# A change to a kernel

A Trainium2 kernel in Tile for eight cores. Each change is traced through the code before it is run; then its result is given, and at the end why.

## The inputs

From the reference program:

~~~python
D_MODEL = 1024
BATCH = 1
SEQ = 1024
DEPTH = 2
LRU_WIDTH = D_MODEL
LRU_BLOCKS = 8
LRU_BLOCK = LRU_WIDTH // LRU_BLOCKS
CONV_WIDTH = 4
LRU_C = 8.0
HEAD_DIM = 64
N_Q_HEADS = D_MODEL // HEAD_DIM
N_KV_HEADS = 2
GQA_GROUP = N_Q_HEADS // N_KV_HEADS
ATTN_WIDTH = N_Q_HEADS * HEAD_DIM
KV_WIDTH = N_KV_HEADS * HEAD_DIM
WINDOW = 128
REL_BUCKETS = 32
REL_MAX_DIST = 128
CHUNK = 128
GMLP_WIDTH = 2 * D_MODEL
GMLP_GROUPS = 8
GMLP_GROUP_DIM = GMLP_WIDTH // GMLP_GROUPS
EPS = 1e-6
N_EVEN = (DEPTH + 1) // 2
N_ODD = DEPTH // 2
IN_A_SPLITS = (LRU_WIDTH, LRU_WIDTH, ATTN_WIDTH, KV_WIDTH, KV_WIDTH, ATTN_WIDTH)
IN_A_WIDTH = sum(IN_A_SPLITS)
OUT_A_WIDTH = LRU_WIDTH + ATTN_WIDTH
IN_C_WIDTH = 3 * GMLP_WIDTH
kernel_name = "hybrid_rglru_swa_sink_chunked_gmlp"
~~~

The reference program's inputs, by name, type and shape, before any split over the cores:

~~~text
x: bfloat16 [1, 1024, 1024]
norm_a: bfloat16 [1, 1024]
w_in_a: bfloat16 [1, 1024, 4352]
conv_w: bfloat16 [1, 4, 1024]
conv_b: bfloat16 [1, 1024]
gate_a_w: bfloat16 [1, 8, 128, 128]
gate_a_b: bfloat16 [1, 1024]
gate_x_w: bfloat16 [1, 8, 128, 128]
gate_x_b: bfloat16 [1, 1024]
lru_lambda: bfloat16 [1, 1024]
q_norm_g: bfloat16 [1, 64]
k_norm_g: bfloat16 [1, 64]
sinks: bfloat16 [1, 16]
w_out_a: bfloat16 [1, 2048, 1024]
rel_bias: bfloat16 [32, 16]
norm_c: bfloat16 [1, 1024]
w_in_c: bfloat16 [1, 1024, 6144]
ln_v_g: bfloat16 [1, 2048]
ln_v_b: bfloat16 [1, 2048]
spatial_w: bfloat16 [1, 8, 128, 128]
spatial_b: bfloat16 [1, 8, 128]
w_out_c: bfloat16 [1, 2048, 1024]
~~~

## The kernel

This version passes the check below.

~~~python
import math
import numpy as np
import ml_dtypes
from concourse import mybir
import concourse.bass as bass
from concourse.replica_groups import get_cc_xor_peer_info
BF = mybir.dt.bfloat16
F32 = mybir.dt.float32
ALU = mybir.AluOpType
ACT = mybir.ActivationFunctionType
AX = mybir.AxisListType
EPS = 1e-6
GROUPS = [list(range(8))]
EIGHT = ("core_a", "core_b", "hbm")
def input_shard_spec():
    return {
        "conv_w": (None, None, EIGHT),
        "conv_b": (None, EIGHT),
        "gate_a_w": (None, EIGHT, None, None),
        "gate_a_b": (None, EIGHT),
        "gate_x_w": (None, EIGHT, None, None),
        "gate_x_b": (None, EIGHT),
        "lru_lambda": (None, EIGHT),
    }
def _tables():
    ident = np.eye(128, dtype=np.float32)
    anti = ident[::-1]
    causal = np.triu(np.ones((128, 128), np.float32))
    consts = np.concatenate([ident, anti, causal], 1)
    w = np.arange(384)
    dist = 255 - w
    ok = (dist >= 0) & (dist < 128)
    d = np.where(ok, dist, 0)
    df = np.maximum(d, 1).astype(np.float32)
    large = 16 + (np.log(df / np.float32(16)) / np.float32(math.log(8.0)) * 16).astype(np.int32)
    bucket = np.where(d < 16, d, np.minimum(large, 31))
    hot = np.zeros((33, 384), np.float32)
    hot[bucket[ok], w[ok]] = 1.0
    hot[32, ~ok] = 1.0
    first = np.zeros((8, 1), np.float32)
    first[0] = -1e9
    return consts.astype(ml_dtypes.bfloat16), hot.astype(ml_dtypes.bfloat16), first
def kernel(tc, ins, outs):
    nc = tc.nc
    out = outs[0]
    ins = {k: v[:] for k, v in ins.items()}
    consts_np, hot_np, first_np = _tables()
    consts_d = nc.inline_tensor(consts_np, name="tab_consts")
    hot_d = nc.inline_tensor(hot_np, name="tab_hot")
    first_d = nc.inline_tensor(first_np, name="tab_first")
    pid = nc.sync.partition_id()
    V, S, T, P = nc.vector, nc.scalar, nc.tensor, nc.gpsimd
    with tc.sbuf_pool(name="per", bufs=1) as per:
        def st(shape, dt, name):
            return per.tile(shape, dt, name=name)
        stream = []
        DATA = mybir.DependencyInfo(mybir.DependencyClass.Sync, mybir.DependencyReason.DATA)
        def load(dst, src, after=None):
            i = nc.sync.dma_start(out=dst, in_=src)
            if len(stream) >= 4:
                tc.add_manual_dep(i.ins, stream[-4].ins.name, DATA, reason="throttle")
            if after is not None:
                tc.add_manual_dep(i.ins, after.ins.name, DATA, reason="behind the gather")
            stream.append(i)
        E = mybir.EngineType
        man = tc.manual_schedule(engines={E.PE, E.DVE, E.Activation, E.Pool, E.SP})
        man.__enter__()
        x_own = st([128, 1024], BF, "x_own")
        xr = ins["x"][0]
        load(x_own[:], xr[bass.ds(pid * 128, 128), :])
        woa = [per.tile([128, 2, 1024], BF, name=f"woa{i}", tag=f"woa{i}") for i in range(8)]
        late = [2, 10, 3, 11]
        def wslot(name, i):
            return per.tile([128, 8, 512], BF, name=name, tag=f"wic{i}")
        wts = st([128, 8, 128], BF, "wts")
        bst = st([128, 8], F32, "bst")
        ncg = st([128, 8], F32, "ncg")
        ident = st([128, 384], BF, "ident")
        recvL = st([128, 8, 128], BF, "recvL")
        recvA = st([128, 8, 128], BF, "recvA")
        I128 = ident[:, 0:128]
        J128 = ident[:, 128:256]
        causT = ident[:, 256:384]
        S.dma_start(out=ident[:], in_=consts_d[:])
        pool_a_cm = tc.sbuf_pool(name="pa", bufs=1)
        pa = pool_a_cm.__enter__()
        ps_cm = tc.psum_pool(name="psa", bufs=1)
        ps = ps_cm.__enter__()
        def at(shape, dt, name, bufs=1, tag=None):
            return pa.tile(shape, dt, name=name, bufs=bufs, tag=tag or name)
        def bank(dt=F32):
            return ps.tile([128, 512 if dt == F32 else 1024], dt, name="s", tag="s", bufs=4)
        def wide():
            return ps.tile([128, 1024], F32, name="w", tag="w", bufs=2)
        hT = at([128, 8, 8, 128], BF, "hT")
        recvG = at([128, 8, 128], BF, "recvG")
        coll = tc.collective(replica_groups=GROUPS, shared_outs=[hT[:], recvL[:], recvG[:]], sems=6, stream="a")
        cc = coll.__enter__()
        w_in = ins["w_in_a"][0].rearrange("(k p) n -> p k n", p=128)
        wkv = at([128, 8, 256], BF, "wkv")
        for q in range(2):
            load(wkv[:, q * 4:q * 4 + 4, :], w_in[:, q * 4:q * 4 + 4, 3072:3328])
        x_prev = at([128, 1024], BF, "x_prev", 1, "xp")
        load(x_prev[:], xr[bass.ds(((pid + 7) % 8) * 128, 128), :])
        pm = at([128, 1], F32, "pm")
        nc.sync.dma_start(out=pm[:], in_=first_d[bass.ds(pid, 1), :].broadcast_to([128, 1]))
        wq = [wslot("wq0", 8), wslot("wq1", 0)]
        wa = at([128, 3, 8, 128], BF, "wa")
        def load_q(n, parts):
            for q in parts:
                load(wq[n][:, 2 * q:2 * q + 2], w_in[:, 2 * q:2 * q + 2, 2048 + n * 512:2560 + n * 512])
        def load_a(i, off, after=None):
            load(wa[:, i], w_in[:, :, bass.ds(pid * 128 + off, 128)], after)
        load_q(0, [0, 1, 2, 3])
        prm = at([128, 24], BF, "prm")
        S.dma_start(out=prm[:, 0:8], in_=ins["norm_a"][0].rearrange("(k p) -> p k", p=128))
        relb = at([33, 16], BF, "relb")
        hot = at([33, 384], BF, "hot")
        V.memset(relb[32:33, :], -1e9)
        S.dma_start(out=relb[0:32, :], in_=ins["rel_bias"])
        S.dma_start(out=hot[:], in_=hot_d[:])
        gw = at([128, 256], BF, "gw")
        S.dma_start(out=gw[:, 0:128], in_=ins["gate_a_w"][0, 0])
        S.dma_start(out=gw[:, 128:256], in_=ins["gate_x_w"][0, 0])
        S.dma_start(out=prm[:, 16:20], in_=ins["conv_w"][0].rearrange("w p -> p w"))
        gqk = at([128, 2, 64], BF, "gqk")
        P.dma_start(out=gqk[:, 0], in_=ins["q_norm_g"].broadcast_to([128, 64]))
        P.dma_start(out=gqk[:, 1], in_=ins["k_norm_g"].broadcast_to([128, 64]))
        for i, nm in enumerate(["conv_b", "gate_a_b", "gate_x_b", "lru_lambda"]):
            P.dma_start(out=prm[:, 20 + i:21 + i], in_=ins[nm].rearrange("o p -> p o"))
        prf = at([128, 8], F32, "prf")
        epst = st([128, 3], F32, "epst")
        V.memset(epst[:, 2:3], -0.5)
        six = st([128, 1], F32, "six")
        V.memset(six[:], 1.0 / 16)
        V.memset(epst[:, 0:1], EPS)
        V.memset(epst[:, 1:2], 64 * EPS)
        V.tensor_scalar(prf[:], prm[:, 0:8], 32.0, None, ALU.mult)
        pf = bank()
        T.matmul(pf[0:16, 0:384], lhsT=relb[:], rhs=hot[:], start=True, stop=True)
        fb = at([16, 384], BF, "fb")
        V.tensor_copy(fb[:], pf[0:16, 0:384])
        fd = nc.dram_tensor("bias_rows", [16, 384], BF)
        warm = wide()
        for i in range(6):
            T.matmul(warm[:, 0:384], lhsT=I128, rhs=ident[:], start=True, stop=True)
        def norm_stats(x, both):
            sq = at([128, 1024], BF, "sq", 1, "t2k")
            ssx = at([128, 2], F32, "ssx", 2)
            rsx = at([128, 1], F32, "rsx", 2)
            S.activation(sq[:, 0:512], x[:, 0:512], ACT.Square, accum_out=ssx[:, 0:1])
            if both:
                V.scalar_tensor_tensor(sq[:, 512:1024], x[:, 512:1024], 1.0, x[:, 512:1024], ALU.mult, ALU.mult, accum_out=ssx[:, 1:2])
            else:
                S.activation(sq[:, 512:1024], x[:, 512:1024], ACT.Square, accum_out=ssx[:, 1:2])
            return ssx, rsx
        def norm_pow(ssx, rsx):
            V.scalar_tensor_tensor(rsx[:], ssx[:, 0:1], 1024 * EPS, ssx[:, 1:2], ALU.add, ALU.add)
            P.tensor_tensor(rsx[:], rsx[:], epst[:, 2:3], ALU.pow)
        def norm_diag(rsx):
            rsl = at([128, 1], F32, "rsl", 2)
            dgx = at([128, 2, 128], BF, "dgx", 2)
            rhi = at([128, 1], BF, "rhi", 2)
            V.tensor_copy(rhi[:], rsx[:])
            V.tensor_scalar(dgx[:, 0, :], I128, rsx[:], None, ALU.mult)
            V.tensor_tensor(rsl[:], rsx[:], rhi[:], ALU.subtract)
            V.tensor_scalar(dgx[:, 1, :], I128, rsl[:], None, ALU.mult)
            return dgx
        def norm_mm(x, dgx, pt, q, n):
            for k in range(n):
                kk = q * n + k
                for c in range(2):
                    T.matmul(pt[:, k, :], lhsT=x[:, kk * 128:(kk + 1) * 128], rhs=dgx[:, c, :], start=(k == 0 and c == 0), stop=(k == n - 1 and c == 1))
        def norm_lo(hi, lo, pts):
            for kk in range(8):
                V.scalar_tensor_tensor(lo[:, kk, :], pts[kk], prf[:, kk:kk + 1], hi[:, kk, :], ALU.mult, ALU.subtract)
        hi_o = at([128, 8, 128], BF, "hi_o")
        lo_o = at([128, 8, 128], BF, "lo_o")
        hi_p = at([128, 8, 128], BF, "hi_p", 1, "xap")
        lo_p = at([128, 8, 128], BF, "lo_p", 1, "xbp")
        so = norm_stats(x_own, True)
        norm_pow(*so)
        sp = norm_stats(x_prev, False)
        dgo = norm_diag(so[1])
        pto = [bank()[:, 0:256].rearrange("p (k t) -> p k t", k=2) for _ in range(4)]
        for q in range(4):
            norm_mm(x_own, dgo, pto[q], q, 2)
            ks = slice(2 * q, 2 * q + 2)
            last_hi = V.tensor_tensor(hi_o[:, ks, :], pto[q], prf[:, ks].unsqueeze(2).broadcast_to([128, 2, 128]), ALU.mult)
            sl = hT[:, ks, :, :]
            inc = cc.remote_dma_broadcast_einops(sl, hi_o[:, ks, :], remote_sem=cc.sems[q], repeat="R p k t -> S p k R t")
            cc.wait_inc(cc.sems[q], inc, acquire=[sl])
            if q == 0:
                norm_pow(*sp)
        def queries_mm(pq, n, h, c):
            for k in range(8):
                T.matmul(pq, lhsT=h[:, k, :], rhs=wq[n][:, k, :], start=(k == 0 and c == 0), stop=(k == 7 and c == 1))
        pq0 = wide()[:, 0:512]
        queries_mm(pq0, 0, hi_o, 0)
        dgp = norm_diag(sp[1])
        ptp = wide()[:].rearrange("p (q k t) -> p q k t", q=2, k=4)
        for q in range(2):
            norm_mm(x_prev, dgp, ptp[:, q], q, 4)
        norm_lo(hi_o, lo_o, [pto[kk // 2][:, kk % 2] for kk in range(8)])
        queries_mm(pq0, 0, lo_o, 1)
        for kk in range(8):
            S.activation(hi_p[:, kk, :], ptp[:, kk // 4, kk % 4], ACT.Copy, scale=prf[:, kk:kk + 1])
        norm_lo(hi_p, lo_p, [ptp[:, kk // 4, kk % 4] for kk in range(8)])
        h_own = (hi_o, lo_o)
        h_prev = (hi_p, lo_p)
        load_a(0, 0, last_hi)
        load_a(1, 1024)
        load_q(1, [0, 1, 2, 3])
        P.dma_start(out=fd[:], in_=fb[:])
        snk = at([128, 16], BF, "snk")
        P.dma_start(out=snk[:], in_=ins["sinks"][0:1, :].broadcast_to([128, 16]))
        P.dma_start(out=prm[:, 8:16], in_=ins["norm_c"][0].rearrange("(k p) -> p k", p=128))
        bsb = at([128, 8], BF, "bsb")
        wsn = at([128, 8, 128], BF, "wsn")
        bias = at([128, 16, 256], BF, "bias")
        fap = fd[:]
        for q in range(4):
            load(bias[:, 4 * q:4 * q + 4], bass.AP(fap.tensor, q * 4 * 384, [[1, 128], [384, 4], [1, 256]]))
        load_a(2, 3328)
        def bias_mask(q):
            V.tensor_scalar(bias[:, 4 * q:4 * q + 4, 0:128], bias[:, 4 * q:4 * q + 4, 0:128], pm[:], None, ALU.add)
        w_oa = ins["w_out_a"][0].rearrange("(k p) n -> p k n", p=128)
        w_ic = ins["w_in_c"][0].rearrange("(k p) n -> p k n", p=128)
        w_oc = ins["w_out_c"][0].rearrange("(k p) n -> p k n", p=128)
        for i in range(8):
            for q in range(2):
                load(woa[i][:, q], w_oa[:, 2 * i + q])
        wic = {}
        def load_c(n):
            if n not in late:
                t = wslot(f"wic{n}", n)
                wic[n] = [t[:, 0:4, :], t[:, 4:8, :]]
            for q in range(4):
                load(wic[n][q // 2][:, (q % 2) * 2:(q % 2) * 2 + 2], w_ic[:, 2 * q:2 * q + 2, n * 512:(n + 1) * 512])
        prl = at([128, 16], F32, "prl")
        s2 = at([128, 1], F32, "s2")
        ns2 = at([128, 1], F32, "ns2")
        l1 = at([128, 1], F32, "l1")
        l2 = at([128, 1], F32, "l2")
        hba = at([128, 2], F32, "hba")
        gf = at([128, 64], F32, "gf")
        nsnk = at([128, 16], F32, "nsnk")
        snkf = at([128, 16], F32, "snkf")
        dg = at([128, 4, 128], BF, "dg")
        def derive_1():
            V.tensor_copy(prl[:, 12:16], prm[:, 20:24])
            V.scalar_tensor_tensor(gf[:], gqk[:, 0], 8.0, gqk[:, 1], ALU.mult, ALU.mult)
            lam = prl[:, 15:16]
            V.tensor_scalar(l1[:], lam, -1.0, None, ALU.mult)
            V.tensor_tensor(l2[:], l1[:], lam, ALU.min)
            V.tensor_scalar(hba[:], prl[:, 13:15], 0.5, None, ALU.mult)
            S.activation(l2[:], l2[:], ACT.Exp)
            S.activation(l2[:], l2[:], ACT.Ln, bias=1.0)
        def derive_2():
            V.scalar_tensor_tensor(s2[:], l1[:], 0.0, l2[:], ALU.max, ALU.add)
            V.tensor_scalar(ns2[:], s2[:], -8.0, None, ALU.mult)
            V.tensor_scalar(s2[:], s2[:], -4.0, None, ALU.mult)
            V.tensor_copy(prl[:, 0:12], prm[:, 8:20])
            V.tensor_scalar(nsnk[:], snk[:], -1.0, None, ALU.mult)
            V.tensor_copy(snkf[:], snk[:])
            V.tensor_copy(ncg[:], prl[:, 0:8])
            for k in range(4):
                V.tensor_scalar(dg[:, k, :], I128, prl[:, 8 + k:9 + k], None, ALU.mult)
        kT = at([128, 2, 2, 256], BF, "kT")
        vt = at([128, 2, 2, 72], BF, "vt")
        V.memset(vt[:, :, :, 64:65], 2.0)
        def norm_sq(src, heads):
            w = heads * 64
            sqk = at([128, 512], F32, "sqk", 1, "t2k")
            S.activation(sqk[:, 0:w], src, ACT.Square)
            return sqk
        def norm_red(sqk, heads):
            w = heads * 64
            ss = at([128, 8], F32, "ss", 2)
            V.tensor_reduce(ss[:, 0:heads], sqk[:, 0:w].rearrange("p (a b) -> p a b", a=heads), AX.X, ALU.add)
            V.tensor_scalar(ss[:, 0:heads], ss[:, 0:heads], 64 * EPS, None, ALU.add)
            P.tensor_tensor(ss[:, 0:heads], ss[:, 0:heads], epst[:, 2:3].broadcast_to([128, heads]), ALU.pow)
            return ss[:, 0:heads].unsqueeze(2).broadcast_to([128, heads, 64])
        def inv_norm(src, heads):
            return norm_red(norm_sq(src, heads), heads)
        def keys_mm(h):
            hi, lo = h
            pk = bank()
            for k in range(8):
                T.matmul(pk[:, 0:256], lhsT=hi[:, k, :], rhs=wkv[:, k, :], start=(k == 0), stop=False)
            for k in range(8):
                T.matmul(pk[:, 0:128], lhsT=lo[:, k, :], rhs=wkv[:, k, 0:128], start=False, stop=(k == 7))
            return pk
        def keys_norm(pk, slot):
            rs = inv_norm(pk[:, 0:128], 2)
            S.copy(vt[:, slot, :, 0:64], pk[:, 128:256].rearrange("p (g d) -> p g d", g=2))
            k32 = at([128, 2, 64], F32, "k32", 2)
            kg = at([128, 2, 64], F32, "kg", 2)
            khl = at([128, 2, 2, 2, 64], BF, "khl", 2)
            V.tensor_tensor(kg[:], pk[:, 0:128].rearrange("p (g d) -> p g d", g=2), gf[:].unsqueeze(1).broadcast_to([128, 2, 64]), ALU.mult)
            V.tensor_tensor(k32[:], kg[:], rs, ALU.mult)
            V.tensor_copy(khl[:, :, 0, :, :], k32[:].unsqueeze(2).broadcast_to([128, 2, 2, 64]))
            V.tensor_tensor(khl[:, :, 1, :, :], k32[:].unsqueeze(2).broadcast_to([128, 2, 2, 64]), khl[:, :, 0, :, :], ALU.subtract)
            return khl
        def keys_t(khl, slot):
            pt = bank(BF)
            for g in range(2):
                for c in range(2):
                    T.transpose(pt[:, (g * 2 + c) * 128:(g * 2 + c + 1) * 128], khl[:, g, c].rearrange("p a b -> p (a b)"), I128)
            V.tensor_copy(kT[:, :, :, slot * 128:(slot + 1) * 128], pt[:, 0:512].rearrange("p (g c t) -> p g c t", g=2, c=2))
        qT = [at([128, 8, 128], BF, f"qT{n}") for n in range(2)]
        def queries_scale(pq, rs):
            q32 = at([128, 8, 64], F32, "q32", 1)
            V.tensor_tensor(q32[:], pq.rearrange("p (h d) -> p h d", h=8), rs, ALU.mult)
            return q32
        def queries_split(q32):
            qhl = at([128, 8, 2, 64], BF, "qhl", 1)
            V.tensor_copy(qhl[:, :, 0, :], q32[:])
            V.tensor_tensor(qhl[:, :, 1, :], q32[:], qhl[:, :, 0, :], ALU.subtract)
            return qhl
        def queries_t(n, qhl):
            pt = bank(BF)
            for h in range(8):
                T.transpose(pt[:, h * 128:(h + 1) * 128], qhl[:, h].rearrange("p a b -> p (a b)"), I128)
            V.tensor_copy(qT[n][:].rearrange("p h t -> p (h t)"), pt[:])
        def scores(g):
            sc = wide()
            sv = sc[:].rearrange("p (h j) -> p h j", h=4)
            kg = g // 2
            for b in range(2):
                T.matmul(sv[:, 2 * b:2 * b + 2, :], lhsT=J128, rhs=bias[:, 4 * g + 2 * b:4 * g + 2 * b + 2, :], start=True, stop=False)
                for h in range(2):
                    hd = 4 * g + 2 * b + h
                    for c in range(2):
                        T.matmul(sv[:, 2 * b + h, :], lhsT=qT[hd // 8][:, hd % 8, :], rhs=kT[:, kg, c, :], start=False, stop=(h == 1 and c == 1))
            return sv
        def softmax(g, sv):
            mx = at([128, 4], F32, "mx", 2)
            es = at([128, 4], F32, "es", 2)
            pe = at([128, 4, 256], BF, "pe", 2)
            hs = slice(4 * g, 4 * g + 4)
            V.tensor_reduce(mx[:], sv, AX.X, ALU.max)
            V.scalar_tensor_tensor(mx[:], mx[:], -1.0, nsnk[:, hs], ALU.mult, ALU.min)
            P.tensor_tensor(es[:], mx[:], snkf[:, hs], ALU.add)
            for h in range(4):
                S.activation(pe[:, h, :], sv[:, h, :], ACT.Exp, bias=mx[:, h:h + 1])
            S.activation(es[:], es[:], ACT.Exp)
            return pe, es
        def probs_t(g, pe, on_act=False):
            pp = bank(BF)
            for h in range(4):
                for c in range(2):
                    T.transpose(pp[:, (h * 2 + c) * 128:(h * 2 + c + 1) * 128], pe[:, h, c * 128:(c + 1) * 128], I128)
            pT = at([128, 4, 2, 128], BF, "pT", 2)
            (S.copy if on_act else V.tensor_copy)(pT[:].rearrange("p h c q -> p (h c q)"), pp[:])
            return pT
        def values(g, pT, es):
            kg = g // 2
            po = bank()
            for h in range(4):
                for c in range(2):
                    T.matmul(po[:, h * 72:h * 72 + 65], lhsT=pT[:, h, c, :], rhs=vt[:, c, kg, 0:65], start=(c == 0), stop=(c == 1))
            pov = po[:, 0:288].rearrange("p (h d) -> p h d", h=4)
            rd = at([128, 4], F32, "rd", 2)
            V.scalar_tensor_tensor(rd[:], es[:], 2.0, pov[:, :, 64], ALU.mult, ALU.add)
            V.reciprocal(rd[:], rd[:])
            V.tensor_tensor(yb[:, g * 256:(g + 1) * 256].rearrange("p (h d) -> p h d", h=4), pov[:, :, 0:64], rd[:].unsqueeze(2).broadcast_to([128, 4, 64]), ALU.mult)
        zaT = at([128, 3 + 1024], BF, "zaT")
        V.memset(zaT[:, 0:3], 0.0)
        xa = at([128, 1024], BF, "xa")
        sg = at([128, 1024], BF, "sg")
        ti = at([128, 1024], F32, "ti")
        aa = at([128, 1024], F32, "aa")
        a2 = at([128, 1024], F32, "a2")
        hbuf = a2
        def zmat(m, hh):
            p = bank()
            for k in range(8):
                T.matmul(p[:], lhsT=wa[:, m, k, :], rhs=hT[:, k, hh * 4:hh * 4 + 4, :], start=(k == 0), stop=(k == 7))
            return p
        def gate_t(p):
            tg = at([128, 512], F32, "tg", 1)
            S.activation(tg[:], p[:], ACT.Tanh, scale=0.5)
            return tg
        def gate_m(p, tg, hh, dst):
            V.scalar_tensor_tensor(dst[:, hh * 512:(hh + 1) * 512], tg[:], 1.0, p[:], ALU.add, ALU.mult)
        def gate(p, hh, dst):
            gate_m(p, gate_t(p), hh, dst)
        def lru_in(hh):
            sl = slice(hh * 512, (hh + 1) * 512)
            pxa = bank()
            for k in range(4):
                T.matmul(pxa[:], lhsT=dg[:, k, :], rhs=zaT[:, hh * 512 + k:hh * 512 + k + 512], start=(k == 0), stop=(k == 3))
            S.activation(xa[:, sl], pxa[:], ACT.Identity, bias=prl[:, 12:13])
        def lru_gates(hh):
            sl = slice(hh * 512, (hh + 1) * 512)
            pri = wide()
            pr = pri[:, 0:512]
            pi = pri[:, 512:1024]
            T.matmul(pr, lhsT=gw[:, 0:128], rhs=xa[:, sl], start=True, stop=True)
            T.matmul(pi, lhsT=gw[:, 128:256], rhs=xa[:, sl], start=True, stop=True)
            tr = aa[:, sl]
            S.activation(tr, pr, ACT.Tanh, bias=hba[:, 0:1], scale=0.5)
            S.activation(ti[:, sl], pi, ACT.Tanh, bias=hba[:, 1:2], scale=0.5)
            S.activation(a2[:, sl], tr, ACT.Exp, bias=ns2[:], scale=ns2[:])
            S.activation(tr, tr, ACT.Exp, bias=s2[:], scale=s2[:])
            V.scalar_tensor_tensor(ti[:, sl], ti[:, sl], 1.0, xa[:, sl], ALU.add, ALU.mult)
        def a2a(dst, src, i):
            inc = cc.remote_dma_broadcast_einops(dst, src, remote_sem=cc.sems[i], rearrange="R p S f -> S p R f")
            cc.wait_inc(cc.sems[i], inc, acquire=[dst])
        yb = at([128, 1024], BF, "yb", 1, "xp")
        pk1 = keys_mm(h_own)
        derive_1()
        sq0 = norm_sq(pq0, 8)
        rs0 = norm_red(sq0, 8)
        kh1 = keys_norm(pk1, 1)
        P.dma_start(out=wsn[:], in_=ins["spatial_w"][0].rearrange("g t s -> t g s"))
        P.dma_start(out=bsb[:], in_=ins["spatial_b"][0].rearrange("g t -> t g"))
        pz = [zmat(0, 0)]
        S.copy(zaT[:, 3:515], pz[0][:])
        q0 = queries_scale(pq0, rs0)
        qh0 = queries_split(q0)
        derive_2()
        pz.append(zmat(0, 1))
        S.copy(zaT[:, 515:1027], pz[1][:])
        pk0 = keys_mm(h_prev)
        sgb = at([128, 8, 128], BF, "sgb", 1, "xap")
        yT = at([128, 8, 128], BF, "yT", 1, "xbp")
        yf = yT[:].rearrange("p a b -> p (a b)")
        sgbf = sgb[:].rearrange("p a b -> p (a b)")
        kh0 = keys_norm(pk0, 0)
        lru_in(0)
        lru_in(1)
        queries_t(0, qh0)
        pg0 = zmat(1, 0)
        gate(pg0, 0, sg)
        lru_gates(0)
        lru_gates(1)
        keys_t(kh1, 1)
        keys_t(kh0, 0)
        for q in range(4):
            bias_mask(q)
        pq1 = bank()[:]
        queries_mm(pq1, 1, hi_o, 0)
        queries_mm(pq1, 1, lo_o, 1)
        sq1_ = norm_sq(pq1, 8)
        S.activation(a2[:], a2[:], ACT.Sqrt, bias=six[:], scale=-1.0 / 16)
        def lru_mul(hh):
            sl = slice(hh * 512, (hh + 1) * 512)
            P.tensor_tensor(ti[:, sl], a2[:, sl], ti[:, sl], ALU.mult)
        def lru_scan(hh):
            sl = slice(hh * 512, (hh + 1) * 512)
            V.tensor_tensor_scan(hbuf[:, sl], aa[:, sl], ti[:, sl], 0.0 if hh == 0 else hbuf[:, 511:512], ALU.mult, ALU.add)
        def lru_out(hh):
            sl = slice(hh * 512, (hh + 1) * 512)
            P.tensor_tensor(yf[:, sl], hbuf[:, sl], sg[:, sl], ALU.mult)
        sc = {}
        sm = {}
        pT = {}
        rs1 = norm_red(sq1_, 8)
        sc[0] = scores(0)
        lru_mul(0)
        lru_mul(1)
        sm[0] = softmax(0, sc[0])
        pg1 = zmat(1, 1)
        tg1 = gate_t(pg1)
        q1 = queries_scale(pq1, rs1)
        qh1 = queries_split(q1)
        sc[1] = scores(1)
        sm[1] = softmax(1, sc[1])
        lru_scan(0)
        gate_m(pg1, tg1, 1, sg)
        lru_out(0)
        lru_scan(1)
        lru_out(1)
        a2a(recvL[:], yT[:], 4)
        pb0 = zmat(2, 0)
        tb0 = gate_t(pb0)
        queries_t(1, qh1)
        pT[0] = probs_t(0, sm[0][0], True)
        gate_m(pb0, tb0, 0, sgbf)
        pb1 = zmat(2, 1)
        tb1 = gate_t(pb1)
        values(0, pT[0], sm[0][1])
        sc[2] = scores(2)
        pT[1] = probs_t(1, sm[1][0], True)
        sm[2] = softmax(2, sc[2])
        gate_m(pb1, tb1, 1, sgbf)
        a2a(recvG[:], sgb[:], 5)
        coll.__exit__(None, None, None)
        sc[3] = scores(3)
        values(1, pT[1], sm[1][1])
        sm[3] = softmax(3, sc[3])
        pw = bank(BF)
        for g in range(8):
            T.transpose(pw[:, g * 128:(g + 1) * 128], wsn[:, g, :], I128)
        V.tensor_tensor(wts[:], pw[:].rearrange("p (g t) -> p g t", g=8), causT.unsqueeze(1).broadcast_to([128, 8, 128]), ALU.mult)
        pacc = wide()
        def out_a(src, ks, ns):
            for k in ks:
                for n in ns:
                    T.matmul(pacc[:, n * 512:(n + 1) * 512], lhsT=src[:, k % 8, :], rhs=woa[k // 2][:, k % 2, n * 512:(n + 1) * 512], start=(k == 0), stop=(k == 15))
        out_a(recvL, range(0, 2), range(2))
        pT[2] = probs_t(2, sm[2][0])
        out_a(recvL, range(2, 4), range(2))
        values(2, pT[2], sm[2][1])
        pT[3] = probs_t(3, sm[3][0])
        out_a(recvL, range(4, 6), range(2))
        def att_t(n):
            py = bank(BF)
            for k in range(4):
                T.transpose(py[:, k * 128:(k + 1) * 128], yb[:, (n * 4 + k) * 128:(n * 4 + k + 1) * 128], I128)
            V.tensor_tensor(recvA[:, n * 4:n * 4 + 4, :], py[:, 0:512].rearrange("p (k t) -> p k t", k=4), recvG[:, n * 4:n * 4 + 4, :], ALU.mult)
        att_t(0)
        values(3, pT[3], sm[3][1])
        out_a(recvL, range(6, 8), range(2))
        out_a(recvA, range(8, 12), [0])
        att_t(1)
        V.tensor_copy(bst[:], bsb[:])
        out_a(recvA, range(8, 10), [1])
        for n in [4, 5, 6, 7, 8, 0, 9, 1]:
            load_c(n)
        for i, n in enumerate(late):
            wic[n] = [per.tile([128, 4, 512], BF, name=f"wic{n}_{h}", tag=f"woa{2 * i + h}")[:] for h in range(2)]
        for n in [10, 2, 11, 3]:
            load_c(n)
        pool_a_cm.__exit__(None, None, None)
        with tc.sbuf_pool(name="pc", bufs=1, reuse_waits="tile") as pc:
            def ct(shape, dt, name, bufs=1):
                return pc.tile(shape, dt, name=name, bufs=bufs)
            woc = [ct([128, 16, 256], BF, f"woc{i}") for i in range(4)]
            lng = ct([128, 2048], BF, "lng")
            lnb = ct([128, 2048], BF, "lnb")
            P.dma_start(out=lng[:], in_=ins["ln_v_g"].broadcast_to([128, 2048]))
            P.dma_start(out=lnb[:], in_=ins["ln_v_b"].broadcast_to([128, 2048]))
            for i in range(4):
                for q in range(4):
                    load(woc[i][:, 4 * q:4 * q + 4], w_oc[:, 4 * q:4 * q + 4, i * 256:(i + 1) * 256])
            x1 = st([128, 1024], F32, "x1")
            x1b = ct([128, 1024], BF, "x1b")
            sq1 = ct([128, 512], BF, "sq1")
            ss1 = ct([128, 2], F32, "ss1")
            hc = ct([128, 8, 128], BF, "hc")
            ptx = ps.tile([128, 2048], BF, name="w", tag="w", bufs=2)
            def residual(n):
                sl = slice(n * 512, (n + 1) * 512)
                V.tensor_tensor(x1b[:, sl], pacc[:, sl], x_own[:, sl], ALU.add)
                V.tensor_tensor(x1[:, sl], pacc[:, sl], x_own[:, sl], ALU.add)
            def norm_c_t(n):
                for k in range(4):
                    T.transpose(ptx[:, n * 1024 + k * 128:n * 1024 + (k + 1) * 128], x1b[:, (n * 4 + k) * 128:(n * 4 + k + 1) * 128], I128)
                V.tensor_tensor(hc[:, 4 * n:4 * n + 4, :], ptx[:, n * 1024:n * 1024 + 512].rearrange("p (k t) -> p k t", k=4), ncg[:, 4 * n:4 * n + 4].unsqueeze(2).broadcast_to([128, 4, 128]), ALU.mult)
                S.activation(sq1[:], x1[:, n * 512:(n + 1) * 512], ACT.Square, accum_out=ss1[:, n:n + 1])
            def zmm(p, n, ks):
                for k in ks:
                    T.matmul(p, lhsT=hc[:, k, :], rhs=wic[n][k // 4][:, k % 4, :], start=(k == 0), stop=(k == 7))
            out_a(recvA, range(12, 16), [0])
            residual(0)
            out_a(recvA, range(10, 14), [1])
            norm_c_t(0)
            out_a(recvA, range(14, 16), [1])
            residual(1)
            pv = [bank() for _ in range(4)]
            for n in range(4):
                zmm(pv[n][:], 4 + n, range(0, 4))
                if n == 0:
                    norm_c_t(1)
            rv = ct([128, 1], F32, "rv")
            hr = ct([128, 1], F32, "hr")
            hr2 = ct([128, 1], F32, "hr2")
            V.tensor_tensor(rv[:], ss1[:, 0:1], ss1[:, 1:2], ALU.add)
            V.tensor_scalar(rv[:], rv[:], 1.0 / 1024, EPS, ALU.mult, ALU.add)
            P.tensor_tensor(hr[:], rv[:], epst[:, 2:3], ALU.pow)
            V.scalar_tensor_tensor(hr2[:], hr[:], 0.5, hr[:], ALU.mult, ALU.mult)
            V.tensor_scalar(hr[:], hr[:], 0.5, None, ALU.mult)
            bn = ct([128, 4, 6], F32, "bn")
            for n in range(4):
                zmm(pv[n][:], 4 + n, range(4, 8))
                V.bn_stats(bn[:, n, :], pv[n][:])
            mv = ct([128, 2], F32, "mv")
            V.bn_aggr(mv[:], bn[:].rearrange("p a b -> p (a b)"))
            c1 = ct([128, 1], F32, "c1")
            c0 = ct([128, 1], F32, "c0")
            V.scalar_tensor_tensor(c1[:], rv[:], EPS, mv[:, 1:2], ALU.mult, ALU.add)
            P.tensor_tensor(c1[:], c1[:], epst[:, 2:3], ALU.pow)
            V.scalar_tensor_tensor(c0[:], mv[:, 0:1], -1.0, c1[:], ALU.mult, ALU.mult)
            vn = ct([128, 2048], BF, "vn")
            for n in range(4):
                sl = slice(n * 512, (n + 1) * 512)
                S.activation(vn[:, sl], pv[n][:], ACT.Identity, bias=c0[:], scale=c1[:])
            for n in range(4):
                sl = slice(n * 512, (n + 1) * 512)
                V.tensor_tensor(vn[:, sl], vn[:, sl], lng[:, sl], ALU.mult)
                V.tensor_tensor(vn[:, sl], vn[:, sl], lnb[:, sl], ALU.add)
            yc = ct([128, 2048], BF, "yc")
            ycT = ct([128, 16, 128], BF, "ycT")
            gat = [per.tile([128, 8, w], BF, name=f"gat{n}", tag=f"wic{4 + n}")[:] for n, w in enumerate([256] * 4)]
            oc_cm = tc.collective(replica_groups=GROUPS, shared_outs=gat, sems=4, stream="out")
            oc = oc_cm.__enter__()
            def yc_t(j):
                pt = bank(BF)
                for k in range(4):
                    T.transpose(pt[:, k * 128:(k + 1) * 128], yc[:, (j * 4 + k) * 128:(j * 4 + k + 1) * 128], I128)
                S.copy(ycT[:, j * 4:j * 4 + 4, :], pt[:, 0:512].rearrange("p (k t) -> p k t", k=4))
            for j in range(4):
                sl = slice(j * 512, (j + 1) * 512)
                new = bank if j else wide
                pg, pu = new()[:, 0:512], new()[:, 0:512]
                zmm(pg, 8 + j, range(8))
                tgc = ct([128, 512], F32, "tgc", 2)
                bc = ct([128, 512], F32, "bc", 2)
                S.activation(tgc[:], pg, ACT.Tanh, scale=hr[:])
                zmm(pu, j, range(8))
                psg = bank()
                for g in range(2):
                    gg = 2 * j + g
                    T.matmul(psg[:, g * 256:(g + 1) * 256], lhsT=wts[:, gg, :], rhs=vn[:, gg * 256:(gg + 1) * 256], start=True, stop=True)
                V.scalar_tensor_tensor(tgc[:], tgc[:], 1.0, pg, ALU.add, ALU.mult)
                for g in range(2):
                    gs = slice(g * 256, (g + 1) * 256)
                    V.scalar_tensor_tensor(bc[:, gs], psg[:, gs], bst[:, 2 * j + g:2 * j + g + 1], tgc[:, gs], ALU.add, ALU.mult)
                V.scalar_tensor_tensor(yc[:, sl], pu, hr2[:], bc[:], ALU.mult, ALU.mult)
                if j > 0:
                    yc_t(j - 1)
            ob = ct([128, 1024], BF, "ob")
            ov = out[0].rearrange("(r p) n -> p r n", p=128)
            pieces = [(i * 256, i * 256 + 256) for i in range(4)]
            acc = [wide(), wide(), bank(), bank()]
            def out_c(n, ks):
                for k in ks:
                    T.matmul(acc[n][:, 0:256], lhsT=ycT[:, k, :], rhs=woc[n][:, k, :], start=(k == 0), stop=(k == 15))
            out_c(0, range(0, 12))
            yc_t(3)
            out_c(1, range(0, 12))
            for n, (a, b) in enumerate(pieces):
                out_c(n, range(12 if n < 2 else 0, 16))
                V.tensor_tensor(ob[:, a:b], acc[n][:, 0:256], x1[:, a:b], ALU.add)
            for arm in tc.SwitchCoreId([E.Pool, E.SP], n=128):
                rank = arm.logical % 8
                if rank:
                    peer = get_cc_xor_peer_info(arm.logical, rank, node_id_4=arm.node_id_4)
                    for n, (a, b) in enumerate(pieces):
                        oc.remote_dma(gat[n][:, rank, :], ob[:, a:b], remote_sem=oc.sems[n], pid=peer.peer_pid, routing_id=peer.peer_routing_id, dma_engine_mask=peer.peer_dma_mask)
                else:
                    oc.wait_entry_barrier(synchronizes=gat)
                    total = sum(bin(get_cc_xor_peer_info(arm.logical + r, r, node_id_4=arm.node_id_4).peer_dma_mask).count("1") for r in range(1, 8))
                    for n, (a, b) in enumerate(pieces):
                        oc.wait_inc(oc.sems[n], total, acquire=[gat[n]])
                        nc.sync.dma_start(out=ov[:, 0, a:b], in_=ob[:, a:b])
                        nc.sync.dma_start(out=ov[:, 1:8, a:b], in_=gat[n][:, 1:8, :])
            oc_cm.__exit__(None, None, None)
        man.__exit__(None, None, None)
        ps_cm.__exit__(None, None, None)
~~~

## The check

Each version is built for the chip and then run in the instruction-level simulator with its race detector on. The run must end, and the outputs must be finite and agree with the reference within bounds. A version can fail by a data race, a semaphore race, a deadlock, NaN or inf, wrong values, a read of memory that it has not written, or a refusal by the build. The simulator fills memory that was never written with NaN and refuses most reads of bytes that still belong to an earlier tile. Tile gives a tile its slot at its first write; tiles of one tag take their slots in the order in which the code first writes them, while other ready work may be reordered; a deadlock over slots is found when the kernel is built.

## Change 1, to the kernel above

~~~diff
--- before.py
+++ after.py
@@ -174,10 +174,46 @@
         def norm_lo(hi, lo, pts):
             for kk in range(8):
                 V.scalar_tensor_tensor(lo[:, kk, :], pts[kk], prf[:, kk:kk + 1], hi[:, kk, :], ALU.mult, ALU.subtract)
+        prl = at([128, 16], F32, "prl")
+        s2 = at([128, 1], F32, "s2")
+        ns2 = at([128, 1], F32, "ns2")
+        l1 = at([128, 1], F32, "l1")
+        l2 = at([128, 1], F32, "l2")
+        hba = at([128, 2], F32, "hba")
+        gf = at([128, 64], F32, "gf")
+        nsnk = at([128, 16], F32, "nsnk")
+        snkf = at([128, 16], F32, "snkf")
+        dg = at([128, 4, 128], BF, "dg")
+        def derive_1():
+            V.tensor_copy(prl[:, 12:16], prm[:, 20:24])
+            lam = prl[:, 15:16]
+            V.tensor_scalar(l1[:], lam, -1.0, None, ALU.mult)
+            V.tensor_tensor(l2[:], l1[:], lam, ALU.min)
+            V.tensor_scalar(hba[:], prl[:, 13:15], 0.5, None, ALU.mult)
+        def derive_act():
+            S.activation(l2[:], l2[:], ACT.Exp)
+            S.activation(l2[:], l2[:], ACT.Ln, bias=1.0)
+        def derive_2():
+            V.tensor_copy(prl[:, 8:12], prm[:, 16:20])
+            for k in range(4):
+                V.tensor_scalar(dg[:, k, :], I128, prl[:, 8 + k:9 + k], None, ALU.mult)
+            V.scalar_tensor_tensor(gf[:], gqk[:, 0], 8.0, gqk[:, 1], ALU.mult, ALU.mult)
+        def derive_3():
+            V.scalar_tensor_tensor(s2[:], l1[:], 0.0, l2[:], ALU.max, ALU.add)
+            V.tensor_scalar(ns2[:], s2[:], -8.0, None, ALU.mult)
+            V.tensor_scalar(s2[:], s2[:], -4.0, None, ALU.mult)
+            V.tensor_copy(prl[:, 0:8], prm[:, 8:16])
+            V.tensor_scalar(nsnk[:], snk[:], -1.0, None, ALU.mult)
+            V.tensor_copy(snkf[:], snk[:])
+            V.tensor_copy(ncg[:], prl[:, 0:8])
         hi_o = at([128, 8, 128], BF, "hi_o")
         lo_o = at([128, 8, 128], BF, "lo_o")
         hi_p = at([128, 8, 128], BF, "hi_p", 1, "xap")
         lo_p = at([128, 8, 128], BF, "lo_p", 1, "xbp")
+        vt = at([128, 2, 2, 72], BF, "vt")
+        V.memset(vt[:, :, :, 64:65], 2.0)
+        zaT = at([128, 3 + 1024], BF, "zaT")
+        V.memset(zaT[:, 0:3], 0.0)
         so = norm_stats(x_own, True)
         norm_pow(*so)
         sp = norm_stats(x_prev, False)
@@ -198,10 +234,13 @@
         pq0 = wide()[:, 0:512]
         queries_mm(pq0, 0, hi_o, 0)
         dgp = norm_diag(sp[1])
+        derive_1()
+        derive_act()
         ptp = wide()[:].rearrange("p (q k t) -> p q k t", q=2, k=4)
         for q in range(2):
             norm_mm(x_prev, dgp, ptp[:, q], q, 4)
         norm_lo(hi_o, lo_o, [pto[kk // 2][:, kk % 2] for kk in range(8)])
+        derive_2()
         queries_mm(pq0, 0, lo_o, 1)
         for kk in range(8):
             S.activation(hi_p[:, kk, :], ptp[:, kk // 4, kk % 4], ACT.Copy, scale=prf[:, kk:kk + 1])
@@ -223,7 +262,7 @@
             load(bias[:, 4 * q:4 * q + 4], bass.AP(fap.tensor, q * 4 * 384, [[1, 128], [384, 4], [1, 256]]))
         load_a(2, 3328)
         def bias_mask(q):
-            V.tensor_scalar(bias[:, 4 * q:4 * q + 4, 0:128], bias[:, 4 * q:4 * q + 4, 0:128], pm[:], None, ALU.add)
+            P.tensor_scalar(bias[:, 4 * q:4 * q + 4, 0:128], bias[:, 4 * q:4 * q + 4, 0:128], pm[:], None, ALU.add)
         w_oa = ins["w_out_a"][0].rearrange("(k p) n -> p k n", p=128)
         w_ic = ins["w_in_c"][0].rearrange("(k p) n -> p k n", p=128)
         w_oc = ins["w_out_c"][0].rearrange("(k p) n -> p k n", p=128)
@@ -237,38 +276,7 @@
                 wic[n] = [t[:, 0:4, :], t[:, 4:8, :]]
             for q in range(4):
                 load(wic[n][q // 2][:, (q % 2) * 2:(q % 2) * 2 + 2], w_ic[:, 2 * q:2 * q + 2, n * 512:(n + 1) * 512])
-        prl = at([128, 16], F32, "prl")
-        s2 = at([128, 1], F32, "s2")
-        ns2 = at([128, 1], F32, "ns2")
-        l1 = at([128, 1], F32, "l1")
-        l2 = at([128, 1], F32, "l2")
-        hba = at([128, 2], F32, "hba")
-        gf = at([128, 64], F32, "gf")
-        nsnk = at([128, 16], F32, "nsnk")
-        snkf = at([128, 16], F32, "snkf")
-        dg = at([128, 4, 128], BF, "dg")
-        def derive_1():
-            V.tensor_copy(prl[:, 12:16], prm[:, 20:24])
-            V.scalar_tensor_tensor(gf[:], gqk[:, 0], 8.0, gqk[:, 1], ALU.mult, ALU.mult)
-            lam = prl[:, 15:16]
-            V.tensor_scalar(l1[:], lam, -1.0, None, ALU.mult)
-            V.tensor_tensor(l2[:], l1[:], lam, ALU.min)
-            V.tensor_scalar(hba[:], prl[:, 13:15], 0.5, None, ALU.mult)
-            S.activation(l2[:], l2[:], ACT.Exp)
-            S.activation(l2[:], l2[:], ACT.Ln, bias=1.0)
-        def derive_2():
-            V.scalar_tensor_tensor(s2[:], l1[:], 0.0, l2[:], ALU.max, ALU.add)
-            V.tensor_scalar(ns2[:], s2[:], -8.0, None, ALU.mult)
-            V.tensor_scalar(s2[:], s2[:], -4.0, None, ALU.mult)
-            V.tensor_copy(prl[:, 0:12], prm[:, 8:20])
-            V.tensor_scalar(nsnk[:], snk[:], -1.0, None, ALU.mult)
-            V.tensor_copy(snkf[:], snk[:])
-            V.tensor_copy(ncg[:], prl[:, 0:8])
-            for k in range(4):
-                V.tensor_scalar(dg[:, k, :], I128, prl[:, 8 + k:9 + k], None, ALU.mult)
         kT = at([128, 2, 2, 256], BF, "kT")
-        vt = at([128, 2, 2, 72], BF, "vt")
-        V.memset(vt[:, :, :, 64:65], 2.0)
         def norm_sq(src, heads):
             w = heads * 64
             sqk = at([128, 512], F32, "sqk", 1, "t2k")
@@ -283,14 +291,14 @@
             return ss[:, 0:heads].unsqueeze(2).broadcast_to([128, heads, 64])
         def inv_norm(src, heads):
             return norm_red(norm_sq(src, heads), heads)
-        def keys_mm(h):
-            hi, lo = h
+        def keys_hi(hi):
             pk = bank()
             for k in range(8):
                 T.matmul(pk[:, 0:256], lhsT=hi[:, k, :], rhs=wkv[:, k, :], start=(k == 0), stop=False)
+            return pk
+        def keys_lo(pk, lo):
             for k in range(8):
                 T.matmul(pk[:, 0:128], lhsT=lo[:, k, :], rhs=wkv[:, k, 0:128], start=False, stop=(k == 7))
-            return pk
         def keys_norm(pk, slot):
             rs = inv_norm(pk[:, 0:128], 2)
             S.copy(vt[:, slot, :, 0:64], pk[:, 128:256].rearrange("p (g d) -> p g d", g=2))
@@ -365,8 +373,6 @@
             V.scalar_tensor_tensor(rd[:], es[:], 2.0, pov[:, :, 64], ALU.mult, ALU.add)
             V.reciprocal(rd[:], rd[:])
             V.tensor_tensor(yb[:, g * 256:(g + 1) * 256].rearrange("p (h d) -> p h d", h=4), pov[:, :, 0:64], rd[:].unsqueeze(2).broadcast_to([128, 4, 64]), ALU.mult)
-        zaT = at([128, 3 + 1024], BF, "zaT")
-        V.memset(zaT[:, 0:3], 0.0)
         xa = at([128, 1024], BF, "xa")
         sg = at([128, 1024], BF, "sg")
         ti = at([128, 1024], F32, "ti")
@@ -409,37 +415,38 @@
             inc = cc.remote_dma_broadcast_einops(dst, src, remote_sem=cc.sems[i], rearrange="R p S f -> S p R f")
             cc.wait_inc(cc.sems[i], inc, acquire=[dst])
         yb = at([128, 1024], BF, "yb", 1, "xp")
-        pk1 = keys_mm(h_own)
-        derive_1()
-        sq0 = norm_sq(pq0, 8)
-        rs0 = norm_red(sq0, 8)
-        kh1 = keys_norm(pk1, 1)
-        P.dma_start(out=wsn[:], in_=ins["spatial_w"][0].rearrange("g t s -> t g s"))
-        P.dma_start(out=bsb[:], in_=ins["spatial_b"][0].rearrange("g t -> t g"))
-        pz = [zmat(0, 0)]
-        S.copy(zaT[:, 3:515], pz[0][:])
-        q0 = queries_scale(pq0, rs0)
-        qh0 = queries_split(q0)
-        derive_2()
-        pz.append(zmat(0, 1))
-        S.copy(zaT[:, 515:1027], pz[1][:])
-        pk0 = keys_mm(h_prev)
+        pk1 = keys_hi(hi_o)
+        keys_lo(pk1, lo_o)
+        pk0 = keys_hi(hi_p)
         sgb = at([128, 8, 128], BF, "sgb", 1, "xap")
         yT = at([128, 8, 128], BF, "yT", 1, "xbp")
         yf = yT[:].rearrange("p a b -> p (a b)")
         sgbf = sgb[:].rearrange("p a b -> p (a b)")
+        sq0 = norm_sq(pq0, 8)
+        kh1 = keys_norm(pk1, 1)
+        rs0 = norm_red(sq0, 8)
+        P.dma_start(out=wsn[:], in_=ins["spatial_w"][0].rearrange("g t s -> t g s"))
+        P.dma_start(out=bsb[:], in_=ins["spatial_b"][0].rearrange("g t -> t g"))
+        for q in range(4):
+            bias_mask(q)
+        pz = [zmat(0, 0)]
+        S.copy(zaT[:, 3:515], pz[0][:])
+        pz.append(zmat(0, 1))
+        S.copy(zaT[:, 515:1027], pz[1][:])
+        keys_lo(pk0, lo_p)
+        lru_in(0)
         kh0 = keys_norm(pk0, 0)
-        lru_in(0)
+        q0 = queries_scale(pq0, rs0)
+        qh0 = queries_split(q0)
+        derive_3()
+        pg0 = zmat(1, 0)
         lru_in(1)
         queries_t(0, qh0)
-        pg0 = zmat(1, 0)
         gate(pg0, 0, sg)
         lru_gates(0)
-        lru_gates(1)
         keys_t(kh1, 1)
         keys_t(kh0, 0)
-        for q in range(4):
-            bias_mask(q)
+        lru_gates(1)
         pq1 = bank()[:]
         queries_mm(pq1, 1, hi_o, 0)
         queries_mm(pq1, 1, lo_o, 1)
@@ -495,17 +502,16 @@
         for g in range(8):
             T.transpose(pw[:, g * 128:(g + 1) * 128], wsn[:, g, :], I128)
         V.tensor_tensor(wts[:], pw[:].rearrange("p (g t) -> p g t", g=8), causT.unsqueeze(1).broadcast_to([128, 8, 128]), ALU.mult)
-        pacc = wide()
-        def out_a(src, ks, ns):
+        pacc = [wide()[:, 0:512], wide()[:, 0:512]]
+        def out_a(src, ks, n):
             for k in ks:
-                for n in ns:
-                    T.matmul(pacc[:, n * 512:(n + 1) * 512], lhsT=src[:, k % 8, :], rhs=woa[k // 2][:, k % 2, n * 512:(n + 1) * 512], start=(k == 0), stop=(k == 15))
-        out_a(recvL, range(0, 2), range(2))
+                T.matmul(pacc[n], lhsT=src[:, k % 8, :], rhs=woa[k // 2][:, k % 2, n * 512:(n + 1) * 512], start=(k == 0), stop=(k == 15))
+        out_a(recvL, range(0, 4), 0)
         pT[2] = probs_t(2, sm[2][0])
-        out_a(recvL, range(2, 4), range(2))
+        out_a(recvL, range(4, 8), 0)
         values(2, pT[2], sm[2][1])
         pT[3] = probs_t(3, sm[3][0])
-        out_a(recvL, range(4, 6), range(2))
+        out_a(recvL, range(0, 4), 1)
         def att_t(n):
             py = bank(BF)
             for k in range(4):
@@ -513,11 +519,11 @@
             V.tensor_tensor(recvA[:, n * 4:n * 4 + 4, :], py[:, 0:512].rearrange("p (k t) -> p k t", k=4), recvG[:, n * 4:n * 4 + 4, :], ALU.mult)
         att_t(0)
         values(3, pT[3], sm[3][1])
-        out_a(recvL, range(6, 8), range(2))
-        out_a(recvA, range(8, 12), [0])
+        out_a(recvL, range(4, 8), 1)
+        out_a(recvA, range(8, 12), 0)
         att_t(1)
         V.tensor_copy(bst[:], bsb[:])
-        out_a(recvA, range(8, 10), [1])
+        out_a(recvA, range(8, 12), 1)
         for n in [4, 5, 6, 7, 8, 0, 9, 1]:
             load_c(n)
         for i, n in enumerate(late):
@@ -541,24 +547,23 @@
             sq1 = ct([128, 512], BF, "sq1")
             ss1 = ct([128, 2], F32, "ss1")
             hc = ct([128, 8, 128], BF, "hc")
-            ptx = ps.tile([128, 2048], BF, name="w", tag="w", bufs=2)
             def residual(n):
                 sl = slice(n * 512, (n + 1) * 512)
-                V.tensor_tensor(x1b[:, sl], pacc[:, sl], x_own[:, sl], ALU.add)
-                V.tensor_tensor(x1[:, sl], pacc[:, sl], x_own[:, sl], ALU.add)
+                V.tensor_tensor(x1b[:, sl], pacc[n], x_own[:, sl], ALU.add)
+                V.tensor_tensor(x1[:, sl], pacc[n], x_own[:, sl], ALU.add)
             def norm_c_t(n):
+                ptx = bank(BF)
                 for k in range(4):
-                    T.transpose(ptx[:, n * 1024 + k * 128:n * 1024 + (k + 1) * 128], x1b[:, (n * 4 + k) * 128:(n * 4 + k + 1) * 128], I128)
-                V.tensor_tensor(hc[:, 4 * n:4 * n + 4, :], ptx[:, n * 1024:n * 1024 + 512].rearrange("p (k t) -> p k t", k=4), ncg[:, 4 * n:4 * n + 4].unsqueeze(2).broadcast_to([128, 4, 128]), ALU.mult)
+                    T.transpose(ptx[:, k * 128:(k + 1) * 128], x1b[:, (n * 4 + k) * 128:(n * 4 + k + 1) * 128], I128)
+                V.tensor_tensor(hc[:, 4 * n:4 * n + 4, :], ptx[:, 0:512].rearrange("p (k t) -> p k t", k=4), ncg[:, 4 * n:4 * n + 4].unsqueeze(2).broadcast_to([128, 4, 128]), ALU.mult)
                 S.activation(sq1[:], x1[:, n * 512:(n + 1) * 512], ACT.Square, accum_out=ss1[:, n:n + 1])
             def zmm(p, n, ks):
                 for k in ks:
                     T.matmul(p, lhsT=hc[:, k, :], rhs=wic[n][k // 4][:, k % 4, :], start=(k == 0), stop=(k == 7))
-            out_a(recvA, range(12, 16), [0])
+            out_a(recvA, range(12, 16), 0)
             residual(0)
-            out_a(recvA, range(10, 14), [1])
+            out_a(recvA, range(12, 16), 1)
             norm_c_t(0)
-            out_a(recvA, range(14, 16), [1])
             residual(1)
             pv = [bank() for _ in range(4)]
             for n in range(4):
~~~

### Trace

1. Hunks in order.
 - `prl` to `dg` move up; the derive code is split into `derive_1`, `derive_act`, `derive_2` and `derive_3`. `vt`, `zaT` and their memsets move up too.
 - `derive_1`, `derive_act` and `derive_2` are called among the norm work.
 - `bias_mask` moves from `V` to `P`.
 - `keys_mm` becomes `keys_hi` and `keys_lo`.
 - The main order changes: `pk0` starts early, `keys_norm(pk1, 1)` comes before `norm_red(sq0, 8)`, `bias_mask` runs earlier, `keys_t` comes before `lru_gates(1)`.
 - `pacc` becomes two tiles of tag "w", and `out_a` takes a single n.
 - `ptx` moves from one "w" tile to a `bank(BF)` of tag "s" per call.
 - The tail `out_a` calls are regrouped.

2. Derived values: is each column written before its read? `derive_1` writes `prl[:, 12:16]` and `hba`, and `derive_act` finishes `l2`. `derive_2` writes `prl[:, 8:12]`, then `dg` and `gf`. `derive_3` writes `s2`, `ns2`, `prl[:, 0:8]`, `nsnk`, `snkf` and `ncg`. The first reads are `gf` in `keys_norm(pk1, 1)`, `dg` in `lru_in(0)`, `prl[:, 12:13]` there, `ns2` in `lru_gates(0)` and `nsnk` in `softmax(0)`. All follow their writers. `snk` is loaded above the `derive_3` call. This closes.

3. `P.tensor_scalar` on `bias`: both operands and `pm` lie in SBUF. The Trainium skill page on PSUM forbids GpSimd only PSUM operands. The `fd` store and the `snk` load precede it on the Pool queue, and the bias loads sit on `nc.sync` behind `load_q(1, ...)`; none of these depends on a later Pool instruction. The first reader is `scores(0)`, later in the code. This closes.

4. PSUM tag "s", 4 slots, early part. `pf` is followed by `pto[0..3]`, then first writes run `pk1`, `pk0`, `pz0`, `pz1`, `pxa0`, `pg0`, `pxa1`, then the queries transpose. `pk1` and its successors use `pto` slots freed by `norm_lo(hi_o, ...)`. `pxa0` needs a release of `pk1`, whose readers are in `keys_norm(pk1, 1)`. `pg0` needs a release of `pk0`, read in `keys_norm(pk0, 0)`, written above `pg0 = zmat(1, 0)`. The order holds provided `keys_norm(pk1, 1)` can run.

5. Does `keys_norm(pk1, 1)` run? Its first line is `inv_norm`, which calls `norm_sq(pk1[:, 0:128], 2)`. That allocates `sqk = at([128, 512], F32, "sqk", 1, "t2k")`: one buffer, tag "t2k". The tag is shared with `sq`, `[128, 1024]` BF; both are 2048 bytes per partition. So exactly one "t2k" tile exists at a time.

6. The "t2k" sequence by hand:
 - `norm_stats(x_own)`: `sq`, no reader after its writers.
 - `norm_stats(x_prev)`: `sq` again, the same.
 - `sq0 = norm_sq(pq0, 8)`: tile A, written by `S.activation(sqk[:, 0:512], ...)`.
 - `kh1 = keys_norm(pk1, 1)`: tile B, first written by `S.activation(sqk[:, 0:128], ...)`, then read by `V.tensor_reduce` in its `norm_red`.
 - `rs0 = norm_red(sq0, 8)`: the `V.tensor_reduce` that reads A.
 B takes its slot at its first write, and that write needs A released. A is released only after its last accessor, the `V.tensor_reduce` of `rs0`.

7. Can that reduce of A run before B exists? The body is inside `man = tc.manual_schedule(engines={E.PE, E.DVE, E.Activation, E.Pool, E.SP})`, which names the DVE and Activation engines. Read as its name says, each keeps code order. On DVE the first item is the reduce of B, followed by the rest of `kh1`, and only then the reduce of A. The chain is: DVE reduce of B waits for the Activation write of B; that write waits for the release of A; the release waits for the DVE reduce of A; that reduce stands behind the reduce of B on DVE. The VectorE queue is strict FIFO, as the Trainium skill's PSUM page states for engine instructions, so nothing slips past at run time.

8. Does the earlier code avoid this shape? It wrote `sq0`, `rs0 = norm_red(sq0, 8)`, then `kh1 = keys_norm(pk1, 1)`, so A was reduced before B was written. The new order swaps exactly these two lines. The later `sq1_` and `rs1` have no `norm_sq` between them, and `kh0` comes after `rs0`, so this is the only crossing. The one escape is a builder that hoists the ready reduce of A on DVE despite the manual schedule.

9. Remaining places.
 - `lo_p` is read by `keys_lo(pk0, lo_p)` after `yT` is declared under "xbp". `yT` is first written in `lru_out(0)`, later, so the slot is still `lo_p`'s.
 - "w": `pacc[0]` and `pacc[1]` take the slots of `sc[2]` and `sc[3]`, freed by the softmax exponentials; `residual` frees both for `pg` and `pu`.
 - Each `out_a` half covers k from 0 to 15 once: 0-4, 4-8, 8-12, 12-16. `att_t(1)` precedes every k of 12 and above.

10. The "s" tail: first writes go `ptx0`, `pv[0]`, `ptx1`, `pv[1]`, `pv[2]`, `pv[3]`. `pv[2]` can use the slot of `ptx0`, and `pv[3]` that of `ptx1`, released by the `hc` multiply on DVE. That multiply stands ahead of `bn_stats`. With slots drawn from a free pool at first write, this closes.

11. Forecast: the single "t2k" buffer, needed by B while A's only reader stands behind B's reader on DVE, forms a cycle in code order on every core. It should be met at the build, before any value is computed. No other place produced a fault. The doubt is only whether DVE may be reordered inside the manual schedule. The expected outcome is a deadlock.

Verdict before the run: it deadlocks (chance of passing: 13 in 100).

### Result

The version deadlocked.

~~~text
concourse.bass_interp.DeadlockException: Deadlock detected!
Tile sqk_401 (needed by I-402, InstActivation from kernel.py::283) is waiting for a slot of tag 't2k' of pool 'pa' (bufs=1); all of that tag's slots are held by sqk_399.
Tile wic0_884 (needed by I-885, InstDMACopy from kernel.py::59) is waiting for a slot of tag 'wic0' (without tag= or offset=, a tile's tag is its name) of pool 'per' (bufs=1); all of that tag's slots are held by wq1_137.
If the tiles on a line above must be live at the same time, raise bufs= for their tag or give some of them another tag.
Core 0, ins I-404, InstTensorReduce from kernel.py::288 deadlocked waiting for instruction I-402, InstActivation from kernel.py::283 to complete in instruction I-404
Core 0, ins I-405, InstTensorScalarPtr from kernel.py::289 deadlocked waiting for instruction I-404, InstTensorReduce from kernel.py::288 to complete in instruction I-405
Core 0, ins I-406, InstTensorTensor from kernel.py::290 deadlocked waiting for instruction I-405, InstTensorScalarPtr from kernel.py::289 to complete in instruction I-406
Core 0, ins I-407, InstTensorCopy from kernel.py::304 deadlocked waiting for instruction I-402, InstActivation from kernel.py::283 to start in instruction I-407
Core 0, ins I-411, InstTensorTensor from kernel.py::308 deadlocked waiting for instruction I-407, InstTensorCopy from kernel.py::304 to complete in instruction I-411
Core 0, ins I-411, InstTensorTensor from kernel.py::308 deadlocked waiting for instruction I-402, InstActivation from kernel.py::283 to complete in instruction I-411
Core 0, ins I-411, InstTensorTensor from kernel.py::308 deadlocked waiting for instruction I-405, InstTensorScalarPtr from kernel.py::289 to start in instruction I-411
Core 0, ins I-412, InstTensorTensor from kernel.py::309 deadlocked waiting for instruction I-411, InstTensorTensor from kernel.py::308 to complete in instruction I-412
[cut]
~~~

## Trying a fix

Steps 6 and 7 found this: sqk_399 is A, sqk_401 is B, I-402 the blocked first write in keys_norm(pk1, 1), I-404 its reduce. Writing B before A lets B be released first and keeps the keys ahead of rs0, as the change intended, within one buffer.

~~~diff
--- before.py
+++ after.py
@@ -423,6 +423,6 @@
         yf = yT[:].rearrange("p a b -> p (a b)")
         sgbf = sgb[:].rearrange("p a b -> p (a b)")
+        kh1 = keys_norm(pk1, 1)
         sq0 = norm_sq(pq0, 8)
-        kh1 = keys_norm(pk1, 1)
         rs0 = norm_red(sq0, 8)
         P.dma_start(out=wsn[:], in_=ins["spatial_w"][0].rearrange("g t s -> t g s"))
~~~

Each t2k tile is now reduced before the next is written: kh1, then sq0 with rs0, then kh0. The ss tiles also keep their order, so kh0 takes the slot that kh1 freed while rs0 is still held. No space is added. A hidden fault may remain: bias_mask on Pool ahead of kh0's pow, or the tag s tail, where pv[3] needs the slot of the second ptx. Both close by hand, so passing is likely. Chance of passing: 86 in 100.

The patched version passed the check.

The run confirms that the new order clears the deadlock for the check; the patched version was not run on a chip. The patch cures the fault. It gives up an early square of `sq0`, which now stands behind the keys' square and the `vt` copy on Activation. "Each t2k tile is now reduced" is too wide: the two `sq` tiles have no reader. The printed lines show no other place to mend.

## Why change 1 failed

The deciding rule starts from the check's own statement: Tile gives a tile its slot at its first write. With the release only after the last accessor (step 6), a tag with one buffer needs the earlier tile's last accessor, reader or writer, to be reachable before the next tile's first write is waited for. Before the change, `rs0 = norm_red(sq0, 8)` stood above `kh1 = keys_norm(pk1, 1)`, and that order protected these lines.

On a chip. The build stops while the instructions are being ordered, so no program exists and nothing reaches a chip.

The trace in hindsight. The forecast was right; steps 5 to 7 decided it and hold. The result settles the doubt left in steps 8 and 11: DVE was not reordered inside the manual schedule.

Step 4 gives the first writes of tag "s" in the right order, but its "`pxa0` needs a release of `pk1`" says too much, and so does the like claim for `pg0` and `pk0`. With slots drawn from a free pool, as step 10 assumes, `pxa0` could also take the slot of `pz[0]`, whose copy into `zaT` it waits for anyway. Nothing in the forecast turns on this.

Step 7 took the meaning of `manual_schedule` from its name, and step 9's slot releases were argued from printed lines; the patched version keeps those lines and passed.

To carry over. When a reorder moves a tile's last use behind the first write of a later tile of the same tag, count the tiles of that tag that are then live. If they outnumber its buffers, check whether the last use that would free a slot waits, directly or through the order of an engine, for the write that needs the slot.
